# A change to a kernel

A Trainium2 kernel in Tile. Each change is traced through the code before it is run; then its result is given, and at the end why.

## The inputs

From the reference program:

~~~python
D_MODEL = 1024
BATCH = 1
SEQ = 256
DEPTH = 2
GRID_W = 64
CTX_LEN = 256
BLOCK_Q = 128
RET_CHUNK = 128
ROPE_THETA = 10000.0
EPS = 1e-6
RET_HEADS = 8
RET_HEAD_DIM = 64
GQA_HEADS = 8
GQA_KV_HEADS = 2
GQA_HEAD_DIM = 64
GQA_GROUP = GQA_HEADS // GQA_KV_HEADS
MLA_HEADS = 8
MLA_Q_RANK = 384
MLA_KV_RANK = 256
MLA_NOPE = 64
MLA_ROPE = 32
MLA_V = 64
FFN_DIM = 2816
N_EXPERTS = 8
TOP_K = 2
EXPERT_DIM = 3584
RET_W = RET_HEADS * RET_HEAD_DIM
GQA_QW = GQA_HEADS * GQA_HEAD_DIM
GQA_KW = GQA_KV_HEADS * GQA_HEAD_DIM
L0_WIDTHS = (RET_W, RET_W, RET_W, RET_W, GQA_QW, GQA_KW, GQA_KW)
L0_IN = sum(L0_WIDTHS)
L0_SPLITS = tuple(int(v) for v in np.cumsum(L0_WIDTHS)[:-1])
L1_WIDTHS = (MLA_Q_RANK, MLA_KV_RANK, MLA_ROPE)
L1_IN = sum(L1_WIDTHS)
L1_SPLITS = tuple(int(v) for v in np.cumsum(L1_WIDTHS)[:-1])
kernel_name = "hybrid_retention_gqa_mla_moe_dit"
~~~

The reference program's inputs, by name, type and shape:

~~~text
x: float32 [1, 256, 1024]
c: float32 [1, 1024]
ctx: float32 [1, 256, 1024]
c_ctx: float32 [1024]
l0_ada_w: float32 [1024, 6144]
l0_ada_b: float32 [6144]
l0_norm1_g: float32 [1024]
l0_norm2_g: float32 [1024]
l0_w_in: float32 [1024, 2816]
l0_ret_log_decay: float32 [2, 8]
l0_q_norm_g: float32 [64]
l0_k_norm_g: float32 [64]
l0_w_out: float32 [1024, 1024]
l0_ffn_w1: float32 [1024, 2816]
l0_ffn_w3: float32 [1024, 2816]
l0_ffn_w2: float32 [2816, 1024]
l1_ada_w: float32 [1024, 6144]
l1_ada_b: float32 [6144]
l1_norm1_g: float32 [1024]
l1_norm2_g: float32 [1024]
l1_w_in: float32 [1024, 672]
l1_q_lora_g: float32 [384]
l1_kv_lora_g: float32 [256]
l1_w_uq: float32 [384, 768]
l1_w_ukv: float32 [256, 1024]
l1_q_nope_g: float32 [64]
l1_q_rope_g: float32 [32]
l1_k_nope_g: float32 [64]
l1_k_rope_g: float32 [32]
l1_w_out: float32 [512, 1024]
l1_router: float32 [1024, 8]
l1_exp_w1: float32 [8, 1024, 3584]
l1_exp_w3: float32 [8, 1024, 3584]
l1_exp_w2: float32 [8, 3584, 1024]
~~~

## The kernel

This version passes the check below. Parts that the changes do not touch are left out, as marked.

~~~python
from contextlib import ExitStack
import concourse.bass as bass
import concourse.tile as tile
from concourse import mybir
from concourse.masks import make_identity
from concourse._compat import with_exitstack
F32 = mybir.dt.float32
F32R = mybir.dt.float32r
I32 = mybir.dt.int32
AF = mybir.ActivationFunctionType
ALU = mybir.AluOpType
AX = mybir.AxisListType
# ... lines 13 to 19 left out
NE = 8
NJ = ED // 512
CAP = 96
MAGIC = float(0x5F3759DF)
BANKS = {"mm": 2, "S": 2, "T": 2, "o": 1, "ada": 1}
class Split:
# ... lines 26 to 31 left out
    def L(self, k, cs):
        return self.part(self.ls, k, cs)
class SplitRow:
# ... lines 35 to 38 left out
    def L(self, k, cs):
        return self.l[:, k:k + 1].to_broadcast([P, cs.stop - cs.start])
@with_exitstack
def hybrid_kernel(ctx: ExitStack, tc: tile.TileContext, i, out):
# ... lines 43 to 48 left out
    units = ctx.enter_context(tc.tile_pool(name="units", bufs=2))
# ... lines 50 to 54 left out
    def psum(tag):
        return psp.tile([P, 512], F32, tag=tag, bufs=BANKS[tag], name=nm("ps"))
# ... lines 57 to 60 left out
    UR = (units, "uraw", 2)
    rings = {"raw": [UR] * 2, "H": [(units, "uH", 2)] * 2, "L": [(units, "uL", 2)] * 2}
    ringpos = {"raw": 0, "H": 0, "L": 0}
    def ring_tile(kind):
        pool, tag, n = rings[kind][ringpos[kind] % len(rings[kind])]
        ringpos[kind] += 1
        return pool.tile([P, 2048], F32 if kind == "raw" else F32R, tag=tag, bufs=n, name=nm(tag))
    def load_unit(src, shape):
        n = shape[0] * shape[1]
        t = ring_tile("raw")
        nc.sync.dma_start(v3(t[:, :n], shape[0]), src)
        return t
    def split_to(H, L, src, inorder=False):
        h = ACT.copy(H, src)
        l = DVE.tensor_sub(L, src, H.bitcast(F32))
# ... lines 76 to 78 left out
    def split_unit(src, shape):
        n = shape[0] * shape[1]
        raw = load_unit(src, shape)
        H, L = ring_tile("H"), ring_tile("L")
        split_to(H[:, :n], L[:, :n], raw[:, :n])
        return v3(H[:, :n], shape[0]), v3(L[:, :n], shape[0])
    def w_src(w, k0, kn, c0, cn):
        return w[k0 * P:(k0 + kn) * P, c0:c0 + cn].rearrange("(k p) c -> p k c", p=P)
    def tok(t):
        return slice(t * P, (t + 1) * P)
    def unit_rows(o, X, wh, wl, k0, kn, ktiles, ts_):
        for k in range(kn):
            mm(o, X.H(k0 + k, ts_), wh[:, k, :], k0 + k == 0, False)
            mm(o, X.L(k0 + k, ts_), wh[:, k, :], False, False)
        for k in range(kn):
            mm(o, X.H(k0 + k, ts_), wl[:, k, :], False, k0 + k == ktiles - 1)
    def rows_gemm(X, w, ktiles, c0, cn, toks, tags, kmax=4, w0=0):
        ps = {t: psum(tag) for t, tag in zip(toks, tags)}
        for k0 in range(0, ktiles, kmax):
            kn = min(kmax, ktiles - k0)
            wh, wl = split_unit(w_src(w, w0 + k0, kn, c0, cn), (kn, cn))
            for t in toks:
                unit_rows(ps[t][:, :cn], X, wh, wl, k0, kn, ktiles, tok(t))
# ... lines 102 to 114 left out
    def block_cols(o, wh, wl, bs, X, cs):
        for k in range(KD):
            mm(o, wh[:, k, bs], X.H(k, cs), k == 0, False)
            mm(o, wh[:, k, bs], X.L(k, cs), False, False)
        for k in range(KD):
            mm(o, wl[:, k, bs], X.H(k, cs), False, k == KD - 1)
    def interleave(*lists):
        todo = []
        for n, l in enumerate(lists):
            total, at = sum(c for c, _ in l), 0
            for c, f in l:
                todo.append(((at + c / 2) / total, n, f))
                at += c
        for _, _, f in sorted(todo, key=lambda x: x[:2]):
            f()
    def rstd(ms, n, scale=None):
# ... lines 131 to 134 left out
        if scale is None:
# ... lines 136 to 176 left out
    class Ada:
# ... lines 178 to 187 left out
        def step(self, n=1):
            for _ in range(n):
                if self.k == KD:
                    return
                raw = self.load(self.k)
                for j in range(4):
                    PE.matmul(self.ps[32 * j:32 * j + 32, :], sil[:, self.k, :], raw[:, 512 * j:512 * j + 512],
# ... lines 195 to 221 left out
    def gate_rows(row, j0, s, pool, tag, bufs=1):
# ... lines 223 to 233 left out
    def norm_rows(xr, pool, junk=None, tag="xn", act=()):
        ms = small.tile([P, 2], F32, tag="ms", name=nm("ms"))
        xn = []
        if not junk:
            both = pool.tile([P, 2, D], F32, tag=tag, bufs=1, name=nm("xn"))
        for t in range(2):
            o = pool.tile([P, D], F32, tag=junk, bufs=1, name=nm("xn")) if junk else both[:, t, :]
            ACT.activation(o, xr[:, t, :], AF.Square, scale=1.0 / 32.0, accum_out=ms[:, t:t + 1])
            xn.append(xr[:, t, :] if junk else o)
        rs = rstd(ms, 2)
        for t in range(2):
            if t in act:
                ACT.activation(xn[t], xr[:, t, :], AF.Identity, scale=rs[:, t:t + 1])
            else:
                DVE.tensor_scalar(xn[t], xr[:, t, :], rs[:, t:t + 1], None, op0=ALU.mult)
        return xn
    def mod_split(xn, s1, sh, s, pool, X, col0, hft="hf", kps=range(KD // 2)):
        for kp in kps:
            ps = psum("T")
            for kk in range(2):
                for t in range(2):
                    transpose(ps[:, kk * 256 + t * P:kk * 256 + (t + 1) * P], xn[t][:, tok(2 * kp + kk)])
            hf = pool.tile([P, 2, 256], F32, tag=hft, bufs=2, name=nm("hf"))
            for kk in range(2):
                k = 2 * kp + kk
                src = ps[:, kk * 256:kk * 256 + 256]
                if kk == 0 and sh is None:
# ... lines 261 to 263 left out
                else:
                    ACT.activation(hf[:, kk, :], src, AF.Identity, scale=s1[:, k, s:s + 1],
                                   bias=0.0 if sh is None else sh[:, k, s:s + 1])
            g, r = 2 * kp // X.per, 2 * kp % X.per
            split_to(X.hs[g][:, r:r + 2, col0:col0 + 256], X.ls[g][:, r:r + 2, col0:col0 + 256], hf)
    def softmax_rows(ps, nk, scale, pool, sums, col, bufs=3):
# ... lines 270 to 309 left out
    xp = ctx.enter_context(tc.tile_pool(name="xp", bufs=1))
# ... lines 311 to 313 left out
    X_TAGS = (("a0", "a2"), ("h0", "h1"))
    def x_tiles(n):
        return [xp.tile([P, 4, 512], F32R, tag=tg, name="x1" + tg) for tg in X_TAGS[n]]
    X = Split(*([t] for t in x_tiles(0)), 4)
    keep_rings = dict(rings)
    CB, H2, H3 = ((xp, t, 1) for t in ("xn", "h2", "h3"))
    rings["raw"] = [UR, UR, CB, H2, H3, UR, UR, H2]
# ... lines 321 to 323 left out
    def ada_loads(q):
        us = [ring_tile("raw") for _ in range(2)]
# ... lines 326 to 346 left out
    xnT = [xp.tile([P, 4, 512], F32, tag=tg, name="xnT" + tg) for tg in ("a1", "a3")]
# ... lines 348 to 354 left out
    def xn_T(s):
        for kp in range(KD // 2):
            ps = psum("S" if kp % 2 else "T")
# ... lines 358 to 364 left out
    ps_bq = {t: psum(tag) for t, tag in zip(TOK, ("mm", "mm", "S", "S"))}
    wbq = {}
    def bq_load(k):
        if k % 4 == 0:
            wbq["H", k // 4], wbq["L", k // 4] = ring_tile("H"), ring_tile("L")
        wbq[k] = lt.tile([P, 512], F32, tag="prob", bufs=4, name=nm("wbq"))
        nc.sync.dma_start(wbq[k], w_in[k * P:(k + 1) * P, 2048:2560])
    def bq_split(k):
        c = tok4(k)
        split_to(wbq["H", k // 4][:, c], wbq["L", k // 4][:, c], wbq[k])
# ... lines 375 to 379 left out
        split_to(X.H(k, slice(0, 512)), X.L(k, slice(0, 512)), hf)
    def tok4(k):
        return slice(512 * (k % 4), 512 * (k % 4) + 512)
    def bq_mm(k):
        H, L, c = wbq["H", k // 4], wbq["L", k // 4], tok4(k)
        for t in TOK:
            mm(ps_bq[t], X.H(k, tok(t)), H[:, c], k == 0, False)
            mm(ps_bq[t], X.L(k, tok(t)), H[:, c], False, False)
            mm(ps_bq[t], X.H(k, tok(t)), L[:, c], False, k == KD - 1)
    for q in range(5):
        if q < 4:
            for k in (2 * q, 2 * q + 1):
                bq_load(k)
            if q < 3:
                loads.append(ada_loads(q + 1))
            if q == 1:
                for l, t in zip((X.hs, X.ls), x_tiles(1)):
                    l.append(t)
# ... lines 398 to 405 left out
    rings["raw"], ringpos["raw"] = keep_rings["raw"], 0
    cb = xp.tile([P, 2048], F32, tag="xn", name="cb")
# ... lines 408 to 436 left out
    def pair_tile(t, name):
        if (name, t // 2) not in pairs_of:
            pairs_of[name, t // 2] = xp.tile([P, 2, D], F32R, tag=f"h{2 + t // 2}", name=nm(name))
# ... lines 440 to 470 left out
    cg = [xp.tile([P, 4, 512], F32R, tag=f"a{2 * n + 1}", name=f"cg{n}") for n in range(2)]
    gst, gqueue = {}, []
    def gqa_scores(t, hp):
# ... lines 474 to 476 left out
        for hf in range(2):
            ps = psum("S")
            for p in range(2):
                mm(ps[:, :nk], gq[t][:, 2 * hp + hf, :], gk[:, hp // 2, p, 512 - nk:512], p == 0, p == 1)
            sps.append(ps)
# ... lines 482 to 486 left out
        gqueue.append((t, hp, nk, pr))
    def gqa_attend():
        t, hp, nk, pr = gqueue.pop(0)
# ... lines 490 to 520 left out
    def rv_evac(u):
        def evac(t, ps):
# ... lines 523 to 530 left out
            for hf in range(2):
                h2 = slice(4 * u + hf, 4 * u + 4, 2)
                split_to(rv[t][:, h2, hf, :], rv[t][:, h2, 1 - hf, :], vc[:, hf::2, :])
        return evac
    def cols_chunks(w, c0, evacs):
        ws = []
        def chunk(b, n, st):
# ... lines 538 to 542 left out
            if n < 2:
                for k in range(4 * n, 4 * n + 4):
                    mm(ps, wh[:, k, tok(b)], X.H(k, slice(0, 512)), k == 0, False)
                    mm(ps, wh[:, k, tok(b)], X.L(k, slice(0, 512)), False, False)
# ... lines 547 to 551 left out
        for b in range(2):
            st = {}
            out.append([(1, lambda b=b, n=n, st=st: chunk(b, n, st)) for n in range(3)])
# ... lines 555 to 571 left out
    for t in (2, 3, 0, 1):
        for hp in range(4):
            if (t, hp) == (3, 0):
                heads.append((0.1, lambda: gqa_pre(0)))
            heads.append((1 if t < 2 else 0.5, lambda t=t, hp=hp: gqa_scores(t, hp)))
            if heads[1:]:
                heads.append((2 if t < 2 else 1, gqa_attend))
# ... lines 579 to 588 left out
    def ret_masks(hp):
        W = []
        for hf in range(2):
# ... lines 592 to 601 left out
            W.append(wf)
# ... lines 603 to 605 left out
    def ret_scores(hp, part):
        qs, ks, _ = PAIRS[part]
        sps = [psum("S"), psum("S")]
# ... lines 609 to 614 left out
        for hf in range(2):
# ... lines 616 to 623 left out
            sts.append(st)
# ... lines 625 to 659 left out
    def wo_load(ch, g):
        raw = ring_tile("raw")
        r3 = v3(raw[:, :], 4)
# ... lines 663 to 668 left out
        H, L = ring_tile("H"), ring_tile("L")
        split_to(H, L, raw)
        wun[ch, g] = v3(H[:, :], 4), v3(L[:, :], 4)
    WO_TAGS = {(0, 0): "mm", (0, 1): "mm", (0, 2): "ada", (0, 3): "S", (1, 0): "o", (1, 1): "S", (1, 2): "mm", (1, 3): "mm"}
    def wo_mm(ch, g, t):
        if (ch, g) not in wun:
# ... lines 675 to 677 left out
        H, L = cg if g else cr
        ps, (wh, wl) = wps[ch, t], wun[ch, g]
        for k in range(4):
            mm(ps, H[:, k, tok(t)], wh[:, k, :], g == 1 and k == 0, False)
            mm(ps, L[:, k, tok(t)], wh[:, k, :], False, False)
        for k in range(4):
            mm(ps, H[:, k, tok(t)], wl[:, k, :], False, g == 0 and k == 3)
    def ret_steps(hp):
        steps = [lambda: ret_scores(hp, "xx")]
        if hp:
            steps.append(lambda: ret_norm(hp - 1))
        steps += [lambda: ret_scores(hp, "xc"), lambda: ret_out(hp, "xx")]
        if hp:
            steps.append(lambda: ret_gate(hp - 1))
        if hp < 3:
            steps.append(lambda: rs.update({("W", hp + 1): ret_masks(hp + 1)}))
# ... lines 694 to 707 left out
    cr = [xp.tile([P, 4, 512], F32R, tag=f"a{n}", name=f"cr{n}") for n in (0, 2)]
# ... lines 709 to 733 left out
    hT = [xp.tile([P, 4, 512], F32R, tag=f"h{n}", name=f"h2{n}") for n in range(4)]
    X2 = Split(hT[:2], hT[2:], 4)
    xn = norm_rows(x_r, xp)
    for t in (2, 3):
        wo_mm(1, 1, t)
    for t in (2, 3):
        mod_split(xn, s2, sh2, 0, lt, X2, 0, kps=(2 * t - 4, 2 * t - 3))
        wo_end(1, t)
    l0.close()
    xq = ctx.enter_context(tc.tile_pool(name="xq", bufs=1))
# ... lines 744 to 748 left out
    xn = norm_rows(c_r, xp, tag="a0")
    mod_split(xn, s2, sh2, 1, ft, X, 256)
# ... lines 751 to 756 left out
    def ffn_act(p1, p3, b, cs):
# ... lines 758 to 761 left out
        split_to(A.H(b, cs), A.L(b, cs), a[:, :n])
    def ffn_pair(part, b0, cs):
        f0, nb, n = PARTS[part][0] + b0, min(2, PARTS[part][1] - b0), cs.stop - cs.start
        ws = [split_unit(w_src(i[w], 0, KD, f0 * P, nb * P), (KD, nb * P)) for w in ("l0_ffn_w1", "l0_ffn_w3")]
        for b in range(nb):
            pp = []
            for w in ws:
                ps = psum("mm")
                block_cols(ps[:, :n], *w, tok(b), X, cs)
                pp.append(ps)
            ffn_act(*pp, b0 + b, cs)
    def ffn_down(part, s):
        f0, nf = PARTS[part]
        for ch in range(2):
            for t, ps in rows_gemm(A, i["l0_ffn_w2"], nf, 512 * ch, 512, (2 * s, 2 * s + 1),
                                   ("S", "S") if ch == 0 else ("T", "T"), w0=f0).items():
                add_gated(ps, (g2x, g2c)[s], (x_r, c_r)[s], t % 2, 512 * ch, 512, ft)
    def new_A():
        aT = [xp.tile([P, 4, 512], F32R, tag=f"a{n}", name=nm(f"a{n}")) for n in range(4)]
        return Split(aT[:2], aT[2:], 4)
    for part in range(2):
# ... lines 783 to 798 left out
        for ch in range(2):
            for t, ps in rows_gemm(A, i["l0_ffn_w2"], nf, 512 * ch, 512, TOK, ("S", "S", "T", "T"), w0=f0).items():
# ... lines 801 to 805 left out
    def new_A1():
        t = [xp.tile([P, 8, 256], F32R, tag=f"a{n}", name=nm(f"a{n}")) for n in range(4)]
# ... lines 808 to 810 left out
    def blk(n, s=1):
# ... lines 812 to 816 left out
        half.append(ps)
# ... lines 818 to 833 left out
    h3x = [xq.tile([P, KD, 256], F32R, tag=f"xp{n}", name=f"h3x{n}") for n in range(2)]
# ... lines 835 to 838 left out
    rout = fa.tile([P, KD, NE], F32, tag="rout", name="rout")
# ... lines 840 to 845 left out
    mk = [xp.tile([96, 8, 256], F32, tag=f"a{2 * n}", name=f"mk{n}") if n == 0 else None for n in range(2)]
    mv = [xp.tile([P, 2, 2, 512], F32R, tag=f"a{2 * n + 1}", name=f"mv{n}") if n == 0 else None for n in range(2)]
    def lora_T(rows, n, gname, X):
        for b in range(n // P):
# ... lines 850 to 855 left out
            split_to(X.H(b, slice(0, 256)), X.L(b, slice(0, 256)), f)
    def lora(ps, n):
        ms = small.tile([P, 2], F32, tag="ms", name=nm("lms"))
        rows = []
        for t in range(2):
            r = ft.tile([P, 384], F32, tag="lr", bufs=2, name=nm("lr"))
            ACT.activation(r[:, :n], ps[t][:, :n], AF.Square, accum_out=ms[:, t:t + 1])
            rows.append(r)
# ... lines 864 to 897 left out
        for ch in range(2):
# ... lines 899 to 902 left out
    def kv_rows(pp, s, tt, kr_, rs2=None):
# ... lines 904 to 906 left out
        for ch in range(2):
            ACT.activation(s3[:, 4 * ch:4 * ch + 4, :], v3(pp[ch][:, :], 4)[:, :, :64], AF.Square, scale=0.125)
        DVE.reduce_sum(kss, s3, axis=AX.X)
        rs = rstd(kss, 8, 1.0 if rs2 is None else rs2[1][:, tt:tt + 1])
        ACT.copy(kr_[:, :, 64:], krr[:, 2 * s + tt, :].unsqueeze(1).to_broadcast([P, 8, 32]))
        for ch in range(2):
            hs = slice(4 * ch, 4 * ch + 4)
            u, rb = v3(pp[ch][:, :], 4)[:, :, :64], rs[:, hs].unsqueeze(2).to_broadcast([P, 4, 64])
            if rs2 is None:
# ... lines 916 to 918 left out
        for ch in range(2):
            u = v3(pp[ch][:, :], 4)[:, :, 64:]
            H, L = (v3(mv[s][:, p, tt, 256 * ch:256 * ch + 256], 4) for p in range(2))
            if rs2 is None:
                split_to(H, L, u)
            else:
                r = rs2[0][:, tt:tt + 1]
                ACT.activation(H, u, AF.Identity, scale=r)
                DVE.scalar_tensor_tensor(L, u, r, H.bitcast(F32), op0=ALU.mult, op1=ALU.subtract)
        return kr_
    def kv_T(kr_, s, tt):
        for ch in range(2):
# ... lines 931 to 936 left out
        for ch in range(2):
# ... lines 938 to 941 left out
        for ch in range(2):
# ... lines 943 to 949 left out
        for ch in range(2):
# ... lines 951 to 960 left out
        for ch in range(2):
# ... lines 962 to 965 left out
    def kr_tile(tag="gx", bufs=1):
        if tag == "xn":
            return v3(xp.tile([P, 2048], F32, tag=tag, name=nm("krx"))[:, :768], 8)
# ... lines 969 to 971 left out
    xn = norm_rows(x_r, xp)
    mod_split(xn, s1, sh1, 0, ft, X3, 0)
# ... lines 974 to 977 left out
    ps_k, ps_b = [psum("S") for _ in range(2)], psum("o")
    for k0 in (0, 4):
        ws = split_unit(w_src(w_in1, k0, 4, 384, 288), (4, 288))
        for t in range(2):
            unit_rows(ps_k[t][:, :288], X3, *ws, k0, 4, KD, tok(t))
        unit_rows(ps_b[:, :288], SHC, *ws, k0, 4, KD, tok(0))
# ... lines 984 to 996 left out
    pk = kv_mm(CK, 0, 0, ws, ("S", "S"))
    lora_T(rows_q, 384, "l1_q_lora_g", CQ)
    k0 = kv_rows(pk, 0, 0, kr_tile())
    pk = kv_mm(CK, 0, 1, ws, ("o", "ada"))
    blk(5)
    k1 = kv_rows(pk, 0, 1, kr_tile("xn"))
    ws = [split_unit(w_src(i["l1_w_uq"], 0, 3, 384 * ch, 384), (3, 384)) for ch in range(2)]
    blk(6)
    kv_T(k0, 0, 0)
    q0 = q_rows(q_mm(0, ws, ("S", "S")), 0)
    blk(7)
    kv_T(k1, 0, 1)
    mqt = xp.tile([96, 2, 4, 256], F32, tag="xn", name="mq")
# ... lines 1010 to 1013 left out
    h3c = [xp.tile([P, KD, 256], F32R, tag=f"h{n}", name=f"h3c{n}") for n in range(2)]
    C3 = Split(h3c[:1], h3c[1:], KD)
    rings["raw"] = [UR] * 2 + [(xq, "xp0", 1), (xq, "xp1", 1), (xp, "h2", 1)]
# ... lines 1017 to 1031 left out
    pc = rows_gemm(A, i["l0_ffn_w2"], nf, 512, 512, (2, 3), ("S", "S"), w0=f0)
# ... lines 1033 to 1037 left out
    for ch in range(2):
# ... lines 1039 to 1048 left out
    for t in range(2):
        r = ft.tile([P, 384], F32, tag="lr", bufs=2, name=nm("lr"))
        DVE.scalar_tensor_tensor(r[:, :256], ps_k[t][:, :256], rs[:, t:t + 1], cbias[:, :256], op0=ALU.mult, op1=ALU.add)
        rows.append(r)
# ... lines 1053 to 1064 left out
    mk[1] = xp.tile([96, 8, 256], F32, tag="a2", name="mk1")
    mv[1] = xp.tile([P, 2, 2, 512], F32R, tag="a3", name="mv1")
# ... lines 1067 to 1069 left out
    pk = [kv_mm(CK, 1, tt, ws, (("S", "S"), ("mm", "mm"))[tt]) for tt in range(2)]
# ... lines 1071 to 1076 left out
    kc.append(kv_rows(pk[1], 1, 1, kr_tile(), (rs2, rs2q)))
# ... lines 1078 to 1081 left out
    o12 = xp.tile([P, 2, 4, 256], F32R, tag="h3", name="o12")
    O = Split([o12[:, 0, :, :]], [o12[:, 1, :, :]], 4)
    xnL = res.tile([P, 2, D], F32R, tag="rc", name="xnL")
    xnH = xq.tile([P, 2, D], F32R, tag="xp0", name="xnH")
    routS = fa.tile([P, KD, NE], F32, tag="routS", name="routS")
    shR = fa.tile([P, NE], F32, tag="shR", name="shR")
    st = {}
    mqueue = []
    def mla_scores(t, h):
        if h % 2 == 0:
            st["sum", t, h // 2] = small.tile([P, 2], F32, tag="msum", name=nm("msum"))
        ps = psum("S")
        for s in range(2):
            mm(ps[:, 256 * s:256 * s + 256], mq[h // 4][:, h % 4, tok(t)], mk[s][:, h, :], True, True)
        mqueue.append(softmax_rows(ps, 512, 96.0 ** -0.5, lt, st["sum", t, h // 2], h % 2, 4))
    def mla_attend(t, hp, between):
        pr = [mqueue.pop(0) for _ in range(2)]
# ... lines 1099 to 1103 left out
        for half in range(2):
# ... lines 1105 to 1110 left out
            pts.append(pt)
            if between:
                between.pop(0)()
# ... lines 1114 to 1130 left out
    def w_out_gated(c):
        raw = load_unit(w_src(i["l1_w_out"], 0, 4, 512 * c, 512), (4, 512))
        for k in range(4):
            nc.gpsimd.tensor_mul(raw[:, 512 * k:512 * k + 512], raw[:, 512 * k:512 * k + 512], g1x[:, 512 * c:512 * c + 512])
        wo_raw.append(raw)
    def out_proj(t, hp):
        if "w" not in st:
            st["w"] = []
            for raw in wo_raw:
                H, L = ring_tile("H"), ring_tile("L")
                split_to(H, L, raw)
                st["w"].append((v3(H[:, :], 4), v3(L[:, :], 4)))
        if hp == 0:
            st["ops"] = [psum("mm") for _ in range(2)]
        for ch in range(2):
# ... lines 1146 to 1148 left out
            mm(ps, O.L(hp, tok(t)), wh[:, hp, :], False, False)
            mm(ps, O.H(hp, tok(t)), wl[:, hp, :], False, hp == 3)
    lg = const.tile([P, 2, NE], F32, tag="lg", name="lg")
    rank = const.tile([P, 2, NE], F32, tag="rank", name="rank")
    m1 = const.tile([P, 2, NE], F32, tag="m1", name="m1")
    m2 = const.tile([P, 2, NE], F32, tag="m2", name="m2")
    sel = const.tile([P, 2, NE], F32, tag="sel", name="sel")
    gat = const.tile([P, 2, NE], F32, tag="gat", name="gat")
    tri = const.tile([P, NE, NE], F32, tag="tri", name="tri")
    nc.sync.dma_start(tri, bass.AP(tensor=i["tri8"].tensor, offset=i["tri8"].offset, ap=[[0, P], [NE, NE], [1, NE]]))
# ... lines 1159 to 1167 left out
    pos = const.tile([P, 2, NE], F32, tag="pos", name="pos")
    zero = fa.tile([P, P], F32R, tag="zero", name="zero")
    ACT.activation(zero, ident, AF.Copy, scale=0.0)
    def route(t, also=lambda n: None):
        ms = small.tile([P, 2], F32, tag="ms2", name=nm("ms2"))
        for ch in range(2):
# ... lines 1174 to 1179 left out
        for ch in range(2):
# ... lines 1181 to 1187 left out
        lps = st["rt"][:, NE * t:NE * t + NE]
        for k in range(KD):
            mm(lps, tT[:, k, :], routS[:, k, :], k == 0, k == KD - 1)
        DVE.tensor_add(ms[:, 0:1], ms[:, 0:1], ms[:, 1:2])
        rs = rstd(ms[:, 0:1], 1)
        ACT.activation(xnH[:, t, :], x_r[:, t, :], AF.Identity, scale=rs)
        also(2)
        DVE.scalar_tensor_tensor(lg[:, t, :], lps, rs, shR, op0=ALU.mult, op1=ALU.add)
        gt = small.tile([P, NE, NE], F32, tag="rgt", bufs=1, name=nm("rgt"))
        eq = small.tile([P, NE, NE], F32, tag="req", bufs=1, name=nm("req"))
        lj = lg[:, t, :].unsqueeze(1).to_broadcast([P, NE, NE])
        le = lg[:, t, :].unsqueeze(2).to_broadcast([P, NE, NE])
        DVE.tensor_tensor(gt, lj, le, op=ALU.is_gt)
        DVE.tensor_tensor(eq, lj, le, op=ALU.is_equal)
        DVE.tensor_mul(eq, eq, tri)
        DVE.tensor_add(gt, gt, eq)
        DVE.reduce_sum(rank[:, t, :], gt, axis=AX.X)
        DVE.tensor_scalar(sel[:, t, :], rank[:, t, :], 1.5, None, op0=ALU.is_lt)
        st["rs", t] = rs
        pps = st["rt"][:, NE * (t + 2):NE * (t + 3)]
        tmp = const.tile([P, NE], F32, tag="rtmp", name=nm("rtmp"))
        DVE.tensor_scalar(tmp, sel[:, t, :], -4096.0, 4096.0, op0=ALU.mult, op1=ALU.add)
        also(3)
        for t_ in range(t + 1):
            mm(pps, trit[:, t - t_, :], sel[:, t_, :], t_ == 0, t_ == t)
        DVE.tensor_add(pos[:, t, :], tmp, pps)
        select(S0, 0, 0, t)
        also(4)
        if t == 0:
            xn_low(0)
    def select(S, half, e, t):
        ins = DVE.tensor_tensor(S[:, t, :, :], iota.unsqueeze(1).to_broadcast([P, 2, P]),
                                pos[:, t, e:e + 2].unsqueeze(2).to_broadcast([P, 2, P]), op=ALU.is_equal)
        if e:
            tc.keep_in_program_order(ins)
    def gather_mm(ps, S, kp, ts):
        for kk in range(2):
            o = ps[:, 256 * kk:256 * kk + 256]
            for t in ts:
                for x_ in (xnH, xnL):
                    mm(o, x_[:, t, tok(2 * kp + kk)], S[:, t, :, :].rearrange("p a b -> p (a b)"),
                       len(ts) == 2 and x_ is xnH and t == 0,
                       x_ is xnL and t == 1 and (kk == 1 or len(ts) == 2))
    first_ps = []
    def gather_first(kp, tag):
        ps = psum(tag)
        tc.keep_in_program_order(PE.matmul(ps, zero, zero[:, 0:1].to_broadcast([P, 512]), start=True, stop=False))
        gather_mm(ps, S0, kp, (0,))
        first_ps.append(ps)
    def xn_low(t):
        for c in range(0, D, 512):
            cs = slice(c, c + 512)
            tc.keep_in_program_order(DVE.scalar_tensor_tensor(
                xnL[:, t, cs], x_r[:, t, cs], st["rs", t], xnH[:, t, cs].bitcast(F32), op0=ALU.mult, op1=ALU.subtract))
    g1x = gate_rows(row1, 0, 0, fa, "gc")
    sh2 = mod_shift(mod_T(row1), 2, "sh2_1")
    S0 = modp.tile([P, 2, 2, P], F32R, tag="adab", name="S0")
    pairs = [(t, hp) for t in range(2) for hp in range(4)]
    ada2.step(2)
    for hf in range(2):
        mla_scores(0, hf)
    row2 = ada2.row()
    for n, (t, hp) in enumerate(pairs):
        nxt = [lambda q=q, hf=hf: mla_scores(q[0], 2 * q[1] + hf) for q in pairs[n + 1:n + 2] for hf in range(2)]
        mla_attend(t, hp, nxt)
        if n < 2:
            w_out_gated(n)
        if n == 1:
            s2 = mod_scale(mod_T(row2), 0, "l1_norm2_g", "s2_1")
            DVE.tensor_mul(routS, rout, s2[:, :, 0:1].to_broadcast([P, KD, NE]))
            lps = psum("ada")
            for k in range(KD):
                mm(lps[:, :NE], sh2[:, k, 0:1].to_broadcast([P, P]), rout[:, k, :], k == 0, k == KD - 1)
            ACT.copy(shR, lps[:, :NE])
        if n == 5:
            for q in range(4):
                out_proj(0, q)
            route(0)
        if n == 6:
            out_proj(1, 0)
        if n == 7:
            out_proj(1, 1)
# ... lines 1270 to 1275 stand in the diff
                9: [("L", 1, c) for c in range(4)]}
    gathers = {1: [(0, "S")], 2: [(1, "S")], 3: [(2, "o"), (3, "mm")]}
    def fill(n):
        for kp, tag in gathers.get(n, ()):
            gather_first(kp, tag)
        for p, u, c in quarters.get(n, ()):
            raw, H, L = first[u]
            cs = slice(512 * c, 512 * c + 512)
            if p == "H":
                ins = ACT.copy(H[:, cs], raw[:, cs])
            else:
                ins = DVE.tensor_sub(L[:, cs], raw[:, cs], H[:, cs].bitcast(F32))
            tc.keep_in_program_order(ins)
    fill(-1)
    route(1, fill)
# ... lines 1291 to 1297 stand in the diff
    outv = rows_view(out)
    g2 = {}
    def weights():
        for m, r in ((m1, 0.0), (m2, 1.0)):
            tc.keep_in_program_order(DVE.tensor_scalar(m, rank, r, None, op0=ALU.is_equal))
        v1 = const.tile([P, 2], F32, tag="v1", name="v1")
        v2 = const.tile([P, 2], F32, tag="v2", name="v2")
        tmp = const.tile([P, 2, NE], F32, tag="rtmp", name="rtmp2")
        DVE.tensor_mul(tmp, m1, lg)
        DVE.reduce_sum(v1, tmp, axis=AX.X)
        DVE.tensor_mul(tmp, m2, lg)
        DVE.reduce_sum(v2, tmp, axis=AX.X)
        DVE.tensor_sub(v2, v2, v1)
        e2 = const.tile([P, 2], F32, tag="e2", name="e2")
        ACT.activation(e2, v2, AF.Exp)
        wt1 = const.tile([P, 2], F32, tag="wt1", name="wt1")
        DVE.tensor_scalar(wt1, e2, 1.0, None, op0=ALU.add)
        DVE.reciprocal(wt1, wt1)
        DVE.tensor_mul(e2, e2, wt1)
        DVE.tensor_mul(gat, m1, wt1.unsqueeze(2).to_broadcast([P, 2, NE]))
        DVE.tensor_mul(tmp, m2, e2.unsqueeze(2).to_broadcast([P, 2, NE]))
        DVE.tensor_add(gat, gat, tmp)
    cmi = const.tile([P, 1], I32, tag="cmi", name="cmi")
    def count():
        ps = psum("ada")
        for t in range(2):
            tc.keep_in_program_order(PE.matmul(ps[:, :NE], trit[:, 1, :], sel[:, t, :], start=t == 0, stop=t == 1))
        cmax = const.tile([P, 1], F32, tag="cmax", name="cmax")
        tc.keep_in_program_order(DVE.reduce_max(cmax, ps[:, :NE], axis=AX.X))
        DVE.tensor_copy(cmi, cmax)
    def moe(half):
        if half:
# ... lines 1330 to 1342 stand in the diff
            tp = psum("T")
            for ee in range(2):
                for t in range(2):
                    transpose(tp[:, tok(2 * ee + t)], Ss[e][:, t, ee, :].bitcast(F32))
            for ee in range(2):
                s = mo.tile([P, 256], F32R, tag="ST", bufs=4, name=nm("ST"))
                ACT.copy(s, tp[:, 256 * ee:256 * ee + 256])
                STs[e + ee] = s
        def gather_step(e, kp, tag=None):
            if e == 0 and half == 0:
                ps = first_ps[kp]
                gather_mm(ps, Ss[e], kp, (1,))
            else:
                ps = psum(tag or ("ada", "o")[kp % 2])
                gather_mm(ps, Ss[e], kp, (0, 1))
            hf = hf_tile(kp, tag)
            for kk in range(2):
                k = 2 * kp + kk
                o = ps[:, 256 * kk:256 * kk + 256]
                if tag and kk:
                    DVE.tensor_scalar(hf[:, kk, :], o, s2[:, k, 0:1], sh2[:, k, 0:1], op0=ALU.mult, op1=ALU.add)
                else:
                    ACT.activation(hf[:, kk, :], o, AF.Identity, scale=s2[:, k, 0:1], bias=sh2[:, k, 0:1])
            def split(ee, pin=False):
                x_ = xe[e + ee]
                split_to(x_[:, 0, 2 * kp:2 * kp + 2, :], x_[:, 1, 2 * kp:2 * kp + 2, :], hf[:, :, tok(ee)], pin)
            split(0)
            if not tag:
                split(1)
            return split
        def hf_tile(kp, tag):
            if tag:
                if kp % 2 == 0:
                    spare.append(mo.tile([P, 2, 2, 256], F32, tag="aa", bufs=2, name=nm("mhf")))
                return spare[-1][:, kp % 2, :, :]
            return mo.tile([P, 2, 256], F32, tag="hf", name=nm("mhf"))
        spare, seconds = [], []
        def transposed(a):
            tp = psum("T")
            for b in range(4):
                transpose(tp[:, CAP * b:CAP * b + CAP], a[:CAP, tok(b)])
            if len(aas) < 2:
                aas.append(mo.tile([P, 2, 4, P], F32R, tag="aa", bufs=2, name=nm("aa")))
                ACT.activation(aas[-1][:, :, :, CAP:].rearrange("p a b c -> p (a b) c"),
                               ident[:, :P - CAP].unsqueeze(1).to_broadcast([P, 8, P - CAP]),
                               AF.Copy, scale=0.0)
            aa = aas[nth[0] % 2]
            nth[0] += 1
            split_to(aa[:, 0, :, :CAP], aa[:, 1, :, :CAP], v3(tp[:, :4 * CAP], 4))
            return aa
        def second(e, j, aa, yps, then=None):
            for u in range(2):
                if u and then:
                    then()
                r0 = (4 * j + 2 * u) * P
                wh, wl = split_unit(i["l1_exp_w2"][e, r0:r0 + 2 * P, :].rearrange("(k p) c -> p k c", p=P), (2, D))
                for ch in range(2):
                    cs = slice(512 * ch, 512 * ch + 512)
                    for k in range(2):
                        b = 2 * u + k
                        mm(yps[ch], aa[:, 0, b, :], wh[:, k, cs], j == 0 and b == 0, False)
                        mm(yps[ch], aa[:, 1, b, :], wh[:, k, cs], False, False)
                for ch in range(2):
                    cs = slice(512 * ch, 512 * ch + 512)
                    for k in range(2):
                        b = 2 * u + k
                        mm(yps[ch], aa[:, 0, b, :], wl[:, k, cs], False, j == NJ - 1 and b == 3)
        def second_last(e, j, aa, yps):
            y = mo.tile([P, 2, D], F32R, tag="y", name=nm("y"))
            for ch in range(2):
                cs = slice(512 * ch, 512 * ch + 512)
                for b0, n in ((0, 4),) if ch == 0 else ((0, 2), (2, 2)):
                    wh, wl = split_unit(w_src(i["l1_exp_w2"][e], 4 * j + b0, n, 512 * ch, 512), (n, 512))
                    for b in range(n):
                        mm(yps[ch], aa[:, 0, b0 + b, :], wh[:, b, :], False, False)
                        mm(yps[ch], aa[:, 1, b0 + b, :], wh[:, b, :], False, False)
                    for b in range(n):
                        mm(yps[ch], aa[:, 0, b0 + b, :], wl[:, b, :], False, b0 + b == 3)
                y_parts(yps, (ch,), y)
                scatter(e, y, (("o", "ada"), ("mm", "mm"))[ch], (ch,))
                for t in range(2):
                    nc.sync.dma_start(outv[:, t, cs], x_r[:, t, cs])
        def y_parts(yps, chs=(0, 1), y=None):
            if y is None:
                y = mo.tile([P, 2, D], F32R, tag="y", name=nm("y"))
            for ch in chs:
                cs = slice(512 * ch, 512 * ch + 512)
                g = mo.tile([P, 512], F32, tag="hf", name=nm("yg"))
# ... lines 1431 to 1439 stand in the diff
                    n += 1
                    l = STs[e][:, tok(t)]
                    mm(ps, l, y[:, 0, cs], True, False)
# ... lines 1443 to 1448 stand in the diff
            fill(5)
        for kp in range(KD // 2):
            seconds.append(gather_step(0, kp, ("ada", "o", "S", "S")[kp]))
# ... lines 1452 to 1458 stand in the diff
                XE = Split([x_[:, 0, :, :]], [x_[:, 1, :, :]], KD)
                pp = []
                for wi, w in enumerate((i["l1_exp_w1"], i["l1_exp_w3"])):
                    ps = psum("mm")
                    for k0 in (0, 4):
                        wh, wl = ready.pop(0) if ready else split_unit(w_src(w[e], k0, 4, 512 * j, 512), (4, 512))
                        unit_rows(ps, XE, wh, wl, k0, 4, KD, tok(0))
                        if seconds and wi == 1:
                            for _ in range(2):
# ... lines 1468 to 1477 stand in the diff
                            if 2 <= j < 6:
                                gather_step(e + 1, j - 2)
                            if j == 6:
                                gather_S(e + 1)
                    pp.append(ps)
                a = mo.tile([P, 512], F32, tag="a", name=nm("ma"))
                tc.keep_in_program_order(ACT.activation(a, pp[0], AF.Silu))
                DVE.tensor_mul(a, a, pp[1])
                if e == 0 and j == 0:
                    gather_S(0)
                if half == 0 and e == 0 and j == 1:
                    weights()
                    count()
                    for ch in range(2):
                        ps = psum("T")
                        mm(ps, ident[:, 64 + 32 * ch:65 + 32 * ch].to_broadcast([P, P]), row2, True, True)
                        g2[ch] = modp.tile([P, 512], F32, tag="adarow", bufs=2, name=nm("g2"))
                        ACT.copy(g2[ch], ps)
                end = (e, j) == (NE - 1, NJ - 1)
                if end:
                    aa = []
# ... lines 1499 to 1511 stand in the diff
        moe(1)
        with tc.If(cm > 2 * CAP):
            moe(2)
_INS = ["x", "c", "ctx", "c_ctx", "l0_ada_w", "l0_ada_b", "l0_norm1_g", "l0_norm2_g", "l0_w_in", "l0_ret_log_decay",
        "l0_q_norm_g", "l0_k_norm_g", "l0_w_out", "l0_ffn_w1", "l0_ffn_w3", "l0_ffn_w2",
        "l1_ada_w", "l1_ada_b", "l1_norm1_g", "l1_norm2_g", "l1_w_in", "l1_q_lora_g", "l1_kv_lora_g",
        "l1_w_uq", "l1_w_ukv", "l1_q_nope_g", "l1_q_rope_g", "l1_k_nope_g", "l1_k_rope_g", "l1_w_out",
        "l1_router", "l1_exp_w1", "l1_exp_w3", "l1_exp_w2"]
def _constants():
    import numpy as np
    def rope(rot):
        t = np.arange(NT)
        row, col = (t // 64).astype(np.float32), (t % 64).astype(np.float32)
        ax = rot // 2
        inv = np.float32(10000.0) ** (-np.arange(0, ax, 2, dtype=np.float32) / np.float32(ax))
        ang = np.concatenate([row[:, None] * inv, col[:, None] * inv], axis=-1)
        cos, sin = np.cos(ang), np.sin(ang)
        ce = np.repeat(cos, 2, axis=1)
        se = np.stack([-sin, sin], axis=-1).reshape(NT, rot)
        return np.stack([ce, se]).astype(np.float32).reshape(2, 2, P, rot).transpose(2, 1, 0, 3)
    dist = np.arange(384)[None, :] - 128 - np.arange(P)[:, None]
    bands = np.stack([dist, np.maximum(dist, 0), np.maximum(-dist, 0)], axis=1).astype(np.float32)
    tri8 = (np.arange(NE)[None, :] < np.arange(NE)[:, None]).astype(np.float32)
    tri128 = np.stack([np.arange(P)[:, None] < np.arange(P)[None, :], np.ones((P, P))], axis=1).astype(np.float32)
    return {"rope_b": rope(64), "rope_m": rope(32), "bands": bands, "tri8": tri8, "tri128": tri128,
            "iota": np.arange(256, dtype=np.float32)}
def kernel(**inputs):
    import numpy as _np
    import concourse.bacc as _bacc
    import concourse.tile as _tile
    from concourse import mybir as _mybir
    from concourse.bass_utils import run_bass_kernel_spmd as _run
    nc = _bacc.Bacc("TRN2", target_bir_lowering=False, num_devices=1)
    arrays, args = {}, {}
    consts = _constants()
    for name in _INS + list(consts):
        a = _np.ascontiguousarray(consts[name] if name in consts else inputs[name])
        arrays[f"in_{name}_dram"] = a
        args[name] = nc.dram_tensor(f"in_{name}_dram", a.shape, _mybir.dt.from_np(a.dtype), kind="ExternalInput").ap()
    out = nc.dram_tensor("out_0_dram", (1, NT, D), F32, kind="ExternalOutput").ap()
    with _tile.TileContext(nc) as tc:
        hybrid_kernel(tc, args, out)
    r = _run(nc, [arrays], core_ids=[0])
    return r.results[0]["out_0_dram"]
~~~

## The check

Each version is built for the chip and then run in the instruction-level simulator with its race detector on. The run must end, and the outputs must be finite and agree with the reference within bounds. A version can fail by a data race, a semaphore race, a deadlock, NaN or inf, wrong values, a read of memory that it has not written, or a refusal by the build. The simulator fills memory that was never written with NaN and refuses most reads of bytes that still belong to an earlier tile. Tile gives a tile its slot at its first write; tiles of one tag take their slots in the order in which the code first writes them, while other ready work may be reordered; a deadlock over slots is found when the kernel is built.

## Change 1, to the kernel above

~~~diff
--- before.py
+++ after.py
@@ -1270,6 +1270,9 @@
     out_proj(1, 2)
     out_proj(1, 3)
     rings["raw"], ringpos["raw"] = [UR] * 2, 0
+    rings["H"].append((xp, "h0", 1))
+    rings["L"].append((xp, "h1", 1))
+    ringpos["H"] = ringpos["L"] = 0
     first = [(load_unit(w_src(i["l1_exp_w1"][0], k0, 4, 0, 512), (4, 512)), ring_tile("H"), ring_tile("L")) for k0 in (0, 4)]
     quarters = {-1: [("H", 0, 0)], 0: [("L", 0, 0)], 1: [("H", 0, 1), ("H", 0, 2), ("H", 0, 3), ("H", 1, 0)],
                 2: [("H", 1, 1), ("H", 1, 2), ("H", 1, 3)], 3: [("L", 0, 1)], 5: [("L", 0, 2), ("L", 0, 3)],
@@ -1291,7 +1294,7 @@
     table(AF.Silu)
     l1.close()
     mo = ctx.enter_context(tc.tile_pool(name="mo", bufs=1))
-    steady = [UR] * 2 + [(xq, "xp1", 1)] + [(xp, t, 1) for t in ("h0", "h1", "h2", "a0", "a2", "xn")] + [(mo, "raw", 2)] * 2
+    steady = [UR] * 2 + [(xq, "xp1", 1)] + [(xp, t, 1) for t in ("h2", "a0", "a2", "xn")] + [(mo, "raw", 2)] * 2
     H3, Y = (xp, "h3", 1), (mo, "y", 1)
     rings["raw"] = (steady + [H3, Y]) * 3 + steady + [H3] + steady * 80
     ringpos["raw"] = 2
@@ -1330,13 +1333,14 @@
             slots(half)
         aas, nth = [], [0]
         STs, xe, Ss = {}, {}, {}
-        def gather_begin(e):
+        def gather_select(e):
             if e == 0 and half == 0:
                 Ss[e] = S0
             else:
                 Ss[e] = modp.tile([P, 2, 2, P], F32R, tag="adab", name=nm("S"))
                 for t in range(2):
                     select(Ss[e], half, e, t)
+        def gather_begin(e):
             for ee in range(2):
                 xe[e + ee] = xp.tile([P, 2, KD, P], F32R, tag=("a1", "a3", "h3")[(e + ee) % 3], name=nm("xe"))
         def gather_S(e):
@@ -1431,9 +1435,9 @@
                 DVE.tensor_mul(g, yps[ch], g2[ch])
                 split_to(y[:, 0, cs], y[:, 1, cs], g)
             return y
-        def scatter(e, y, tags=("o",), chs=(0, 1)):
+        def scatter(e, y, tags=("o",), chs=(0, 1), ts=(0, 1)):
             n = 0
-            for t in range(2):
+            for t in ts:
                 for ch in chs:
                     cs = slice(512 * ch, 512 * ch + 512)
                     ps = psum(tags[n % len(tags)])
@@ -1443,6 +1447,7 @@
                     mm(ps, l, y[:, 1, cs], False, True)
                     DVE.scalar_tensor_tensor(x_r[:, t, cs], ps, gat[:, t, e:e + 1], x_r[:, t, cs],
                                              op0=ALU.mult, op1=ALU.add)
+        gather_select(0)
         gather_begin(0)
         if half == 0:
             xn_low(1)
@@ -1452,7 +1457,7 @@
             if half == 0:
                 fill(6 + kp)
         ready = [(v3(H[:, :], 4), v3(L[:, :], 4)) for _, H, L in first] if half == 0 else []
-        pend, yst, yps = None, None, None
+        pend, yps, yrest, todo = None, {}, None, []
         for e in range(NE):
             for j in range(NJ):
                 x_ = xe[e]
@@ -1468,10 +1473,18 @@
                                 seconds.pop(0)(1, True)
                         if wi == 0 and k0 == 0:
                             if pend is not None:
-                                pend = (pend[0], pend[1], transposed(pend[2]), pend[3])
-                            if yst is not None and j == 1:
-                                scatter(*yst)
-                                yst = None
+                                pend = (pend[0], pend[1], transposed(pend[2]))
+                            if yrest is not None:
+                                y = y_parts(yps[yrest], (0,))
+                            if j > 1 and todo:
+                                ey, y, ch, t = todo.pop(0)
+                                scatter(ey, y, chs=(ch,), ts=(t,))
+                        if wi == 0 and k0 == 4 and yrest is not None:
+                            y_parts(yps.pop(yrest), (1,), y)
+                            todo = [(yrest, y, ch, t) for ch in range(2) for t in range(2)]
+                            yrest = None
+                        if wi == 0 and k0 == 4 and e % 2 == 0 and e < NE - 2 and j == 5:
+                            gather_select(e + 2)
                         if wi == 0 and k0 == 4 and e % 2 == 1 and e < NE - 1:
                             if j == 1:
                                 gather_begin(e + 1)
@@ -1499,13 +1512,14 @@
                     def then():
                         aa.append(transposed(a))
                 if pend is not None:
-                    second(*pend, then if end else None)
+                    pe = pend[0]
+                    if pend[1] == 0:
+                        yps[pe] = [psum("S"), psum("S")]
+                    second(*pend, yps[pe], then if end else None)
                     if pend[1] == NJ - 1:
-                        yst = (pend[0], y_parts(pend[3]))
-                if j == 0:
-                    yps = [psum("S"), psum("S")]
-                pend = (e, j, a, yps)
-        second_last(pend[0], pend[1], aa[0], pend[3])
+                        yrest = pe
+                pend = (e, j, a)
+        second_last(pend[0], pend[1], aa[0], yps[pend[0]])
     moe(0)
     cm = nc.values_load(cmi[0:1, 0:1], min_val=0, max_val=256)
     with tc.If(cm > CAP):
~~~

### Trace

**Step 1. The hunks.**
- 1270: `rings["H"]` and `rings["L"]` each gain a third entry, (xp,"h0",1) and (xp,"h1",1). Both positions reset to 0.
- 1291: `steady` loses h0 and h1, so the raw ring list changes length.
- 1330: `gather_begin` is split; the S tile (modp "adab") and its selects move into `gather_select`.
- 1431: `scatter` gains `ts`.
- 1447: `gather_select(0)` is called first.
- 1452: `yps` becomes a dict; `yrest` and `todo` are added.
- 1468: y_parts moves to j = 1 in two halves, scatters go one per j in 2..5, and `gather_select(e + 2)` comes at even e, j = 5.
- 1499: `yps[pe]` (PSUM tag "S") is allocated at the first `second` of an expert.

**Step 2. Rings H and L.** `first` takes H and L at positions 0 and 1, hence uH, uH and uL, uL; the third call takes h0 and h1. A tile is `[P, 2048]`, 8192 bytes per partition, and `h3c` with tag h0/h1 is `[P, KD, 256]` F32R, also 8192 bytes, so the slot does not grow. Are h0 and h1 still wanted by another tile? C3 and SHC belong to the layer-1 key, value and latent work, which the code writes before `out_proj(1, 2)`. The raw ring no longer names the two tags. No conflicting tile appears in the printed lines after this point.

**Step 3. PSUM "S".** At (e+1, 0) `second` of (e, 6) ends the accumulation and sets `yrest = e`. At (e+1, 1), `y_parts(yps[yrest], (0,))` reads one bank and `y_parts(yps.pop(yrest), (1,), y)` reads the other. The end of that iteration has `pend[1] == 0` and allocates two new S tiles. For e = 0 the two S banks that `gather_step(0, kp, ...)` used for kp = 2, 3 are read at once by the evacuation. The reads precede the new first writes. At the end `yps[7]` still exists for `second_last`. This part holds.

**Step 4. Scatters and ST.** At e = 1, `todo` is made at j = 1 with four entries and popped at j = 2, 3, 4, 5, so it is empty before j = 6. `STs[1]` is read at e = 2, j 2..5. The "ST" tag has four buffers; STs 4 and 5 are written at e = 3, j = 6, after that. `gat` and `g2` are written at e = 0, j = 1, before the first `y_parts` at e = 1, j = 1. Tag "o" serves scatter at k0 = 0 and gather at k0 = 4; each tile is read before the next. No loss here.

**Step 5. Selects.** `gather_select(e + 2)` runs at e = 0, 2, 4, j = 5, giving `Ss[2]`, `Ss[4]`, `Ss[6]`. Their readers are `gather_step(e + 1, j - 2)` and, at j = 6, `gather_S(e + 1)`, at e = 1, 3, 5. The previous S was last read at j = 6 of the odd expert before, or for S0 by `gather_S(0)` at e = 0, j = 0. Each is written before it is read.

**Step 6. Raw ring, length.** New `steady` has 2 (UR) + 1 (xp1) + 4 (h2, a0, a2, xn) + 2 (mo raw) = 9 entries. `(steady + [H3, Y]) * 3 + steady + [H3] + steady * 80` has 33 + 10 + 720 = 763 entries. Before the change it had 39 + 12 + 880 = 931. H3 now stands at 9, 20, 31, 42 and Y at 10, 21, 32. `ringpos` never resets in the printed lines of `moe`, and `ring_tile` takes it modulo the length.

**Step 7. Half 0.** NJ = 3584 / 512 = 7, so there are 56 iterations. w1 and w3 take 4 units each iteration, minus 2 from `ready`: 222. `second` takes 2 for 55 pends: 110. `second_last` takes 1 + 2 = 3. The total is 335, from position 2 to 337. H3 at 42 is loaded at (1, 0), for w3. xe[2], tag "h3", is first written at (1, 2) by `gather_step(2, 0)`. Y is last used at 32, in e = 0, before the first real y at (1, 1). Half 0 is in order.

**Step 8. Halves 1 and 2.** Half 1 takes 224 + 113 = 337 units: 337 to 674, with no wrap. Half 2 takes 674 to 1011, beyond 763. Does the wrap meet a live tile? It comes after 763 − 674 = 89 units. Expert 0 takes 28 + 12 = 40, expert 1 takes units 40 to 81, and expert 2 takes 82 to 123, so the wrap is at e = 2, j = 1. Index 9 (H3) is unit 98, the 16th of expert 2 counting from 0: j = 2, the u = 0 load of `second(2, 1, ...)`. Index 10 (Y) is unit 99, u = 1 of the same call.

At that point `xe[2]` has tag `("a1","a3","h3")[2 % 3]`, which is h3, with one buffer. It is the moving source `XE` of every w1 and w3 product of expert 2, up to j = 6. The raw tile needs the h3 slot, which frees only after those products at j = 6.

Could the j = 3..6 products go ahead? Each needs H and L tiles. The unit-98 split writes one of uH or h0, and the next tile of that tag must be first written after it. With three ring entries only a few later units can fill, far from the 26 left to the expert's end. The y accumulation also needs this `second` in between. So the load waits for the j = 6 matmuls, and these wait for splits behind the load.

Y is also caught: the y of e = 1 is made at (2, 1) and now read by scatters at j = 2..5, while unit 99 asks for its slot at j = 2.

**Step 9. The old wrap, for the count.** With 931 the wrap was 257 units into half 2, at e = 6. The H3 entries then met no live h3, since xe[5] was finished and xe[6], xe[7] are in a1, a3. So the count agrees with a passing base, and the shortened ring moves the wrap to expert 2.

**Step 10. Does moe(2) matter?** It stands under `with tc.If(cm > 2 * CAP)`, but its instructions are traced and scheduled whatever the runtime value. Slots are assigned at build, so the cycle appears there. `slots(half)` has its definition left out; nothing printed shows it touching the ring.

**Step 11. Weighing.** The buffer moves in H, L, S, y and ST hold in halves 0 and 1. The raw ring, shortened with the same factor of 80, wraps in half 2 onto h3 while xe[2] lives there. The forecast is a slot deadlock at build.

Verdict before the run: it deadlocks (chance of passing: 5 in 100).

### Result

The version deadlocked.

~~~text
DeadlockException: Deadlock detected!
Tile h3_4462_24675 (needed by I-24676, InstDMACopy from kernel.py::71) is waiting for a slot of tag 'h3' of pool 'xp' (bufs=1); all of that tag's slots are held by xe_4253_23567.
Tile h0_4479_24762 (needed by I-24764, InstTensorCopy from kernel.py::74) is waiting for a slot of tag 'h0' of pool 'xp' (bufs=1); all of that tag's slots are held by h0_4466_24695.
Tile uraw_4511_24941 (needed by I-24942, InstDMACopy from kernel.py::71) is waiting for a slot of tag 'uraw' of pool 'units' (bufs=2); all of that tag's slots are held by uraw_4469_24712, uraw_4474_24741.
Tile xp1_4520_24989 (needed by I-24990, InstDMACopy from kernel.py::71) is waiting for a slot of tag 'xp1' of pool 'xq' (bufs=1); all of that tag's slots are held by xp1_4478_24760.
Tile h2_4525_25011 (needed by I-25012, InstDMACopy from kernel.py::71) is waiting for a slot of tag 'h2' of pool 'xp' (bufs=1); all of that tag's slots are held by h2_4481_24778.
Tile a0_4528_25029 (needed by I-25030, InstDMACopy from kernel.py::71) is waiting for a slot of tag 'a0' of pool 'xp' (bufs=1); all of that tag's slots are held by a0_4485_24799.
Tile a2_4532_25050 (needed by I-25051, InstDMACopy from kernel.py::71) is waiting for a slot of tag 'a2' of pool 'xp' (bufs=1); all of that tag's slots are held by a2_4488_24817.
Tile xn_4535_25068 (needed by I-25069, InstDMACopy from kernel.py::71) is waiting for a slot of tag 'xn' of pool 'xp' (bufs=1); all of that tag's slots are held by xn_4492_24836.
Tile raw_4539_25087 (needed by I-25088, InstDMACopy from kernel.py::71) is waiting for a slot of tag 'raw' of pool 'mo' (bufs=2); all of that tag's slots are held by raw_4497_24865, raw_4501_24884.
Tile y_4550_25149 (needed by I-25150, InstDMACopy from kernel.py::71) is waiting for a slot of tag 'y' of pool 'mo' (bufs=1); all of that tag's slots are held by y_4508_24923.
If the tiles on a line above must be live at the same time, raise bufs= for their tag or give some of them another tag.
[cut]
~~~

## Trying a fix

Steps 6 and 8 found this. `h3_4462`, loaded at line 71, is index 9 after the 763-entry ring wraps; `xe_4253` is `xe[2]`, holding 'h3'. Dropping two `steady` entries set it off. Three halves reach position 1011, so the ring needs at least 1011 entries: 108 or more repeats.

~~~diff
--- before.py
+++ after.py
@@ -1297,5 +1297,5 @@
     steady = [UR] * 2 + [(xq, "xp1", 1)] + [(xp, t, 1) for t in ("h2", "a0", "a2", "xn")] + [(mo, "raw", 2)] * 2
     H3, Y = (xp, "h3", 1), (mo, "y", 1)
-    rings["raw"] = (steady + [H3, Y]) * 3 + steady + [H3] + steady * 80
+    rings["raw"] = (steady + [H3, Y]) * 3 + steady + [H3] + steady * 112
     ringpos["raw"] = 2
     outv = rows_view(out)
~~~

The ring grows to 33 + 10 + 9 * 112 = 1051 entries, above the last position used, 1010, so neither H3 nor Y is asked for again after position 42. The list adds no tile tag and no bytes. Halves 1 and 2 then cycle only through `steady`. The remaining risk is a race or a wrong value that the build failure hid, in the moved scatters or in the use of h0 and h1; the printed order shows none. Chance of passing: 88 in 100.

The patched version passed the check.

The run confirms that a ring with no wrap removes the deadlock, and it shows none of the feared races or wrong values; the patched version was not run on a chip. The patch cures the fault for the check and gives up no part of the change. H3 and Y stay out of halves 1 and 2. The try's "needs at least 1011 entries" is too strict: that length is what keeps the ring from wrapping at all, and the ring of 931 entries wrapped and passed before the change. Another place to mend, not tried, is `ringpos["raw"]`, which could be set back to the start of the `steady` tail before `moe(2)`.

## Why change 1 failed

The check's own text gives the start of the deciding rule: Tile gives a tile its slot at its first write, and tiles of one tag are first written in code order. In a tag with one buffer the slot then stays with the earlier tile until its last reader.

Before the change, the ring of 931 entries also wrapped in half 2, but 257 units in, at e = 6. No xe tile held h3 there, so only the length of the list kept its H3 entries clear of a live tile.

On a chip. The build stops while the instructions are being ordered, so no program exists and nothing reaches a chip.

The trace in hindsight. The forecast was right, and step 8 decided it: the wrap at unit 89 and H3 at unit 98 recount.

Step 8 is false in "Y is also caught". By the numbering, unit 99's raw tile likely lies between `h3_4462` and `h0_4466`, and `h0_4466` holds its slot, so that unit's copy into H had been placed, after its load into the y slot. The listed `y_4550` waits for `y_4508`, a later load behind the h3 cycle.

Step 8's "the 26 left" counts unit 98 itself; the units after it, 99 to 123, are 25. Step 8 is false in calling `xe[2]` the moving source: `unit_rows` passes `X.H(...)` in the place of `lhsT`, so it is the stationary operand and the 512 weight columns move. The hold on h3 is the same.

Step 3 is false for half 0 in "used for kp = 2, 3": there `gather_step(0, kp, ...)` takes `first_ps[kp]`, and `gathers` gives "S" to kp = 0 and 1. Only halves 1 and 2 use S for kp = 2 and 3.

Step 2 rested partly on left-out lines for the earlier users of h0 and h1, and step 10 on the unseen `slots(half)`. The patched version leaves the H and L rings, the S banks and the scatters as they were, and it passes, so those doubts are settled for the build and for the parts that the simulator ran. Halves 1 and 2 stand under `tc.If`, and nothing printed shows whether the check's inputs made them run.

To carry over. When entries leave a repeated list that is indexed modulo its length, recount the list against every use, conditional blocks traced at build included. Then check which tile holds each special entry's slot at the wrap.
